# A change to a kernel

A Trainium2 kernel in raw Bass for eight cores. Each change is traced through the code before it is run; then its result is given, and at the end why.

## The inputs

From the reference program:

~~~python
D_MODEL = 1024
BATCH = 8
SEQ = 2048
DEPTH = 2
GRID_W = 64
CTX_LEN = 256
RET_HEADS = 4
RET_DIM = 64
RET_W = RET_HEADS * RET_DIM
RET_CHUNK = 128
MLA_HEADS = 8
MLA_NOPE = 64
MLA_ROPE = 32
MLA_V = 64
MLA_Q_RANK = 256
MLA_KV_RANK = 128
MLA_W = MLA_HEADS * MLA_V
POOL_GROUPS = 4
POOL_WINDOWS = (2, 4, 8, 16)
POOL_W = D_MODEL - RET_W - MLA_W
POOL_GDIM = POOL_W // POOL_GROUPS
MIX_W = RET_W + MLA_W + POOL_W
IN_SIZES = (RET_W, RET_W, RET_W, RET_W, MLA_Q_RANK, MLA_KV_RANK, MLA_ROPE, POOL_W)
IN_W = sum(IN_SIZES)
D_FF = 4 * D_MODEL
Q_BLOCK = 128
ROPE_BASE = 10000.0
EPS = 1e-6
def setup_inputs(seed: int = 0) -> dict:
    key = jax.random.key(seed)
    ks = jax.random.split(key, 20)
    f32 = jnp.float32
    def nrm(k, shape, fan_in):
        return jax.random.normal(k, shape, f32) * (fan_in ** -0.5)
    def gain(k, shape):
        return 1.0 + 0.02 * jax.random.normal(k, shape, f32)
    base = 1.0 - 2.0 ** (-5.0 - jnp.arange(RET_HEADS, dtype=f32))
    logit = jnp.log(base) - jnp.log1p(-base)
    ret_decay_logit = jnp.broadcast_to(logit, (DEPTH, 2, RET_HEADS)) + 0.1 * jax.random.normal(ks[12], (DEPTH, 2, RET_HEADS), f32)
    return {
        "x": jax.random.normal(ks[0], (BATCH, SEQ, D_MODEL), f32),
        "c": jax.random.normal(ks[1], (BATCH, D_MODEL), f32),
        "ctx": jax.random.normal(ks[2], (BATCH, CTX_LEN, D_MODEL), f32),
        "c_ctx": jax.random.normal(ks[3], (D_MODEL,), f32),
        "w_ada": nrm(ks[4], (DEPTH, D_MODEL, 6 * D_MODEL), D_MODEL),
        "b_ada": 0.01 * jax.random.normal(ks[5], (DEPTH, 6 * D_MODEL), f32),
        "norm_mix": gain(ks[6], (DEPTH, D_MODEL)),
        "w_in": nrm(ks[7], (DEPTH, D_MODEL, IN_W), D_MODEL),
        "q_norm": gain(ks[8], (DEPTH, MLA_Q_RANK)),
        "w_uq": nrm(ks[9], (DEPTH, MLA_Q_RANK, MLA_HEADS * (MLA_NOPE + MLA_ROPE)), MLA_Q_RANK),
        "kv_norm": gain(ks[10], (DEPTH, MLA_KV_RANK)),
        "w_ukv": nrm(ks[11], (DEPTH, MLA_KV_RANK, MLA_HEADS * (MLA_NOPE + MLA_V)), MLA_KV_RANK),
        "ret_decay_logit": ret_decay_logit,
        "w_pool": nrm(ks[13], (DEPTH, POOL_GROUPS, POOL_GDIM, POOL_GDIM), POOL_GDIM),
        "pool_scale": 1.0 + 0.1 * jax.random.normal(ks[14], (DEPTH, POOL_W), f32),
        "w_out": nrm(ks[15], (DEPTH, MIX_W, D_MODEL), MIX_W),
        "norm_mlp": gain(ks[16], (DEPTH, D_MODEL)),
        "w_ff1": nrm(ks[17], (DEPTH, D_MODEL, D_FF), D_MODEL),
        "w_ff2": nrm(ks[18], (DEPTH, D_FF, D_MODEL), D_FF),
        "norm_final": gain(ks[19], (D_MODEL,)),
    }
~~~

## The kernel

This version passes the check below. Parts that the changes do not touch are left out, as marked.

~~~python
import numpy as np
from contextlib import ExitStack
import concourse.bass as bass
import concourse.mybir as mybir
from concourse.bass_utils import run_bass_kernel_spmd
F32 = mybir.dt.float32
BF16 = mybir.dt.bfloat16
ALU = mybir.AluOpType
AF = mybir.ActivationFunctionType
AX = mybir.AxisListType
D = 1024
T = 2304
NT = 18
BLK = [(0, 256), (256, 512), (768, 512), (1280, 512), (1792, 512)]
EPS = 1e-6
SCALE_MLA = 96.0 ** -0.5
B_ORDER = [1, 0] + list(range(17, 1, -1))
class Sig:
# ... lines 19 to 21 left out
    def at(self, *key):
        return (self.sem, 0) if Sig.counting else (self.sem, self.n[key])
    def tick(self, *key):
        if Sig.counting:
            assert key not in self.n, key
            self.total += self.step
            self.n[key] = self.total
        else:
            self.told += self.step
            assert self.n[key] == self.told, (key, self.n[key], self.told)
        return self.sem, self.step
class Counting:
    def wait_ge(self, *a, **k):
        return self
    then_inc = matmul = transpose = activation = tensor_tensor = tensor_scalar = tensor_copy = wait_ge
    scalar_tensor_tensor = reduce_sum = reciprocal = memset = affine_select = dma_start = drain = wait_ge
class Arena:
    def __init__(self, nc, base, limit):
        self.nc, self.off, self.limit, self.n = nc, base, limit, 0
    def alloc(self, name, shape, dt, off=None):
        sz = 2 if dt == BF16 else 4
        for s in shape[1:]:
            sz *= s
        sz = (sz + 63) // 64 * 64
        if off is None:
            off = self.off
            self.off += sz
        assert off + sz <= self.limit, "SBUF overflow: %s needs %d at %d" % (name, sz, off)
        self.n += 1
        return self.nc.alloc_sbuf_tensor_at("%s_%d" % (name, self.n), list(shape), dt, offset=off)
# ... lines 52 to 55 left out
def qblocks(l):
    return [0, 1, 2, 3, 4] if l == 0 else [1, 2, 3, 4]
# ... lines 58 to 61 left out
def att_steps(l):
# ... lines 63 to 69 left out
    for qi, bi in enumerate(order):
        jobs = [(bi, h, p) for h in range(8) for p in range(npair(bi))]
# ... lines 72 to 87 left out
def build_nc():
# ... lines 89 to 93 left out
    w_ada_d = din("w_ada", [2, D, 6144])
# ... lines 95 to 120 left out
    def bank(b, p0, p1, c0, c1):
        if b < 4:
            o = 512 * (b % 2)
            return ps2[b // 2][p0:p1, o + c0:o + c1]
        if b < 7:
            return ps1[b - 4][p0:p1, c0:c1]
        return psT32[p0:p1, c0:c1]
    ar = Arena(nc, 16512, 229344)
    X = ar.alloc("X", [128, 8, T], F32)
    H_OFF = ar.off
    H = ar.alloc("H", [128, 8, T], BF16)
    ident = ar.alloc("ident", [128, 128], BF16)
    ones = ar.alloc("ones", [128, 128], BF16)
# ... lines 134 to 140 left out
    A12 = [ar.alloc("A1", [128, 2, 8, 2], F32), ar.alloc("A2", [128, 2, 8, 2], F32)]
    AF_ = ar.alloc("AFin", [128, 8], F32)
# ... lines 143 to 146 left out
    lg = ar.alloc("lg", [128, 2, 2, 4], F32)
    lg2 = ar.alloc("lg2", [128, 2, 2, 2], F32)
    ones2 = ar.alloc("ones2", [128, 128], BF16)
    ecol = ar.alloc("ecol", [128, 2], F32)
    small = ar.alloc("small", [128, 64], F32)
    epsb = ar.alloc("epsb", [128, 4], F32)
    base = ar.off
# ... lines 154 to 160 stand in the diff
    Wg = ar.alloc("Wg", [128, 8, 256], BF16)
    Wout_r = ar.alloc("Wout_r", [128, 2, 1024], BF16)
    rope = [ar.alloc("rope", [128, 2, 512], F32) for _ in range(2)]
    kr = ar.alloc("kr", [128, 2, T], BF16)
    vbt = ar.alloc("vbt", [128, NT, 256], BF16)
    Wvf = ar.alloc("Wvf", [128, 8, 256], F32, off=ar.off)
    Sbf = ar.alloc("Sbf", [128, NT, 2, 2, 64], BF16)
    t1f = [ar.alloc("t1f", [128, 512], F32) for _ in range(2)]
    t2f = [ar.alloc("t2f", [128, 512], F32) for _ in range(2)]
# ... lines 170 to 174 left out
    Sf = [ar.alloc("Sf", [128, 2, 64], F32) for _ in range(4)]
    r1 = ar.off
# ... lines 177 to 180 left out
    vw = [ar.alloc("vw", [128, 512], BF16) for _ in range(4)]
# ... lines 182 to 184 left out
    ar.off = r1
    qr = [ar.alloc("qr", [128, 2, 512], BF16) for _ in range(2)]
    qd = [ar.alloc("qd", [128, 2, 512], BF16) for _ in range(2)]
    sqr = ar.alloc("sqr", [128, 2, 512], BF16)
    mixr = [ar.alloc("mixr", [128, 2, 512], BF16) for _ in range(2)]
    SD = [ar.alloc("SD", [128, 2, 2, 2, 128], BF16) for _ in range(2)]
# ... lines 191 to 193 left out
    ar.off = base
# ... lines 195 to 199 left out
    pooledT = [ar.alloc("pooledT", [64, 4, 128], BF16) for _ in range(2)]
    mixp = [ar.alloc("mixp", [64, 4, 512], BF16) for _ in range(2)]
    QRING = 10
    ar.off = base
    cqn = ar.alloc("cqn", [128, 2, T], BF16)
    ckvn = ar.alloc("ckvn", [128, T], BF16)
    rden = ar.alloc("rden", [128, 512], F32, off=ar.off)
    kpe96 = ar.alloc("kpe96", [128, T], BF16)
    rq = [ar.alloc("rq", [128, 2, 512], F32) for _ in range(2)]
# ... lines 209 to 211 left out
    qpe = ar.alloc("qpe", [128, 2, 512], BF16, off=ar.off)
    Wukv = ar.alloc("Wukv", [128, 1024], BF16)
    Wout_m = ar.alloc("Wout_m", [128, 4, 1024], BF16)
    m1 = ar.off
    Wm1 = ar.alloc("Wm1", [128, 8, 416], BF16)
    Wm2 = ar.alloc("Wm2", [128, 8, 96], BF16)
    sqc = [ar.alloc("sqc", [128, 3, 512], BF16) for _ in range(2)]
    rsc = [ar.alloc("rsc", [128, 2, 512], F32) for _ in range(2)]
    ar.off = m1
    kTm = ar.alloc("kTm", [128, 8, T], BF16, off=H_OFF)
    vaug = ar.alloc("vaug", [128, NT, 4, 192], BF16)
    qTh = [ar.alloc("qTh", [128, 512], BF16) for _ in range(QRING)]
    PT = [ar.alloc("PT", [128, 1024], BF16) for _ in range(3)]
    mixm = [ar.alloc("mixm", [128, 4, 512], BF16) for _ in range(2)]
    ar.off = base
    W1 = [ar.alloc("W1", [128, 8, 512], BF16) for _ in range(3)]
# ... lines 228 to 234 stand in the diff
    x_in = [sig("x_in%d" % c, 16) for c in range(8)]
    const_in = sig("const_in", 16)
    wada_in = [sig("wada_in%d" % i, 16) for i in range(2)]
    wk_in, wq_in, wg_in, woutr_in = sig("wk_in", 16), sig("wq_in", 16), sig("wg_in", 16), sig("woutr_in", 16)
    wvf_in, rtab_in, rope_in = sig("wvf_in", 16), sig("rtab_in", 16), [sig("rope_in%d" % i, 16) for i in range(2)]
    wu_in, wpl_in, woutp_in, bands_in = sig("wu_in", 16), sig("wpl_in", 16), sig("woutp_in", 16), sig("bands_in", 16)
    wm1_in, wm2_in = sig("wm1_in", 16), sig("wm2_in", 16)
    ang_in = [sig("angles_in%d" % i, 16) for i in range(2)]
    wuq_in, wukv_in, woutm_in = sig("wuq_in", 16), sig("wukv_in", 16), sig("woutm_in", 16)
    w1_in = [sig("w1_in%d" % i, 16) for i in range(3)]
    w2_in = [sig("w2_in%d" % i, 16) for i in range(3)]
    out_done = [sig("out_done%d" % i, 16) for i in range(4)]
    consts_set = sig("consts_set")
    small_act, small_dve = sig("small_act"), sig("small_dve")
    ada_mm, mod_set, a_set = sig("ada_mm"), sig("mod_set"), sig("a_set")
    sq_done, ss_done, ln_done, rs_done = sig("sq_done"), sig("ss_done"), sig("ln_done"), sig("rs_done")
    tf_done, h_done = sig("tf_done"), sig("h_done")
# ... lines 252 to 260 left out
    ff1_done, relu_done, h1_done, ff2_done, x2_done = (sig("ff1_done"), sig("relu_done"), sig("h1_done"),
                                                       sig("ff2_done"), sig("x2_done"))
    ost_done = sig("ost_done")
    stage_end = {e: sig("stage_" + e) for e in ("pe", "act", "dve", "pool", "sp")}
    ADA = [(0, j) for j in range(6)] + [(1, j) for j in range(6)]
    adai = {k: i for i, k in enumerate(ADA)}
    NORMS = [(0, 0, range(5)), (0, 1, range(5)), (1, 0, range(5)), (1, 1, range(1, 5)), (2, 0, range(1, 5))]
    norm_blocks = {(l, p): list(b) for l, p, b in NORMS}
    def stage_over(e, name, l, stage):
        e.drain().then_inc(*stage_end[name].tick(l, stage))
        for other in stage_end:
            if other != name:
                e.wait_ge(*stage_end[other].at(l, stage))
    def mod(l, vi, c, w):
        return modT[:, l, vi * 8 + c, w:w + 1]
    def xblk(c, bi):
        t0, n = BLK[bi]
        return X[:, c, t0:t0 + n]
    def xupdate(dve, l, gvi, oc, bi, b):
        n = BLK[bi][1]
        return dve.scalar_tensor_tensor(out=xblk(oc, bi), in0=bank(b, 0, 128, 0, n), scalar=mod(l, gvi, oc, int(bi == 0)),
                                        in1=xblk(oc, bi), op0=ALU.mult, op1=ALU.add)
    def sp_setup(sp):
        for c in range(8):
            sp.dma_start(out=X[:, c, :], in_=xT_d[c * 128:(c + 1) * 128, :]).then_inc(*x_in[c].tick())
        sp.dma_start(out=cc[:, :, :], in_=cc_d.rearrange("p (k w) -> p k w", w=2)).then_inc(*const_in.tick(0))
        sp.dma_start(out=bT[:, :, :], in_=b_ada_d.rearrange("p (l m) -> p l m", l=2)).then_inc(*const_in.tick(1))
        sp.dma_start(out=gmix[:, :, :], in_=gmix_d.rearrange("p (l c) -> p l c", l=2)).then_inc(*const_in.tick(2))
        sp.dma_start(out=gmlp[:, :, :], in_=gmlp_d.rearrange("p (l c) -> p l c", l=2)).then_inc(*const_in.tick(3))
        sp.dma_start(out=gfin[:, :], in_=gfin_d).then_inc(*const_in.tick(4))
        sp.dma_start(out=qn[:, :, :], in_=qn_d.rearrange("p (l c) -> p l c", l=2)).then_inc(*const_in.tick(5))
        sp.dma_start(out=kvn[:, :], in_=kvn_d).then_inc(*const_in.tick(6))
        sp.dma_start(out=psc[:, :, :], in_=psc_d.rearrange("p (l g) -> p l g", l=2)).then_inc(*const_in.tick(7))
        sp.dma_start(out=lgt[:, :], in_=logit_d).then_inc(*const_in.tick(8))
        sp.dma_start(out=ecol[:, :], in_=ecol_d).then_inc(*const_in.tick(9))
        sp.dma_start(out=small[:, 32:34], in_=ecol_d).then_inc(*const_in.tick(10))
    def pool_setup(pool):
# ... lines 298 to 301 left out
        pool.memset(ones[:, :], 1.0).then_inc(*consts_set.tick(2))
        pool.memset(epsb[:, 0:1], 1024.0 * EPS).then_inc(*consts_set.tick(3))
        pool.memset(epsb[:, 1:2], EPS).then_inc(*consts_set.tick(4))
        pool.memset(epsb[:, 2:3], 1.0).then_inc(*consts_set.tick(5))
        pool.memset(epsb[:, 3:4], 0.0).then_inc(*consts_set.tick(6))
    def act_setup(act):
        act.wait_ge(*const_in.at(10))
        act.wait_ge(*consts_set.at(6))
        act.activation(out=small[:, 0:16], in_=cc[:, :, :].rearrange("p k w -> p (k w)"), func=AF.Exp,
                       scale=-1.0).then_inc(*small_act.tick("c"))
        act.activation(out=small[:, 16:32], in_=lgt[:, :], func=AF.Exp, scale=-1.0).then_inc(*small_act.tick("lg0"))
        act.wait_ge(*small_act.at("lg0"))
        act.activation(out=small[:, 16:32], in_=small[:, 16:32], func=AF.Ln,
                       bias=epsb[:, 2:3]).then_inc(*small_act.tick("lg1"))
        act.wait_ge(*small_dve.at("lg"))
    def dve_setup(dve):
        dve.memset(ones2[:, :], 0.0).then_inc(*small_dve.tick("z2"))
        dve.wait_ge(*small_dve.at("z2"))
# ... lines 320 to 323 left out
        dve.tensor_scalar(out=small[:, 0:16], in0=small[:, 0:16], scalar1=1.0, scalar2=None,
                          op0=ALU.add).then_inc(*small_dve.tick("c1"))
        dve.wait_ge(*small_dve.at("c1"))
        dve.reciprocal(out=small[:, 0:16], in_=small[:, 0:16]).then_inc(*small_dve.tick("c2"))
        dve.wait_ge(*small_dve.at("c2"))
        dve.tensor_tensor(out=silc[:, :, :].rearrange("p k w -> p (k w)"), in0=cc[:, :, :].rearrange("p k w -> p (k w)"),
                          in1=small[:, 0:16], op=ALU.mult).then_inc(*small_dve.tick("silc"))
        dve.wait_ge(*small_act.at("lg1"))
        dve.tensor_scalar(out=lg[:, :, :, :].rearrange("p l d h -> p (l d h)"), in0=small[:, 16:32], scalar1=-1.0,
                          scalar2=None, op0=ALU.mult).then_inc(*small_dve.tick("lg0"))
        dve.wait_ge(*small_dve.at("lg0"))
        by_pair = lg[:, :, :, :].rearrange("p l d (a b) -> p l d a b", b=2)
        dve.tensor_copy(out=lg2[0:64, :, :, :], in_=by_pair[0:64, :, :, :, 0])
        dve.tensor_copy(out=lg2[64:128, :, :, :], in_=by_pair[64:128, :, :, :, 1]).then_inc(*small_dve.tick("lg"))
        dve.tensor_scalar(out=AF_[:, :], in0=gfin[:, :], scalar1=32.0, scalar2=None,
# ... lines 339 to 345 stand in the diff
            pool.wait_ge(*ada_mm.at(*ADA[i - 2]))
        pool.dma_start(out=wada_slot(l, j)[:, :, :],
                       in_=w_ada_d[l].rearrange("(k p) n -> p k n", p=128)[:, :, j * 1024:(j + 1) * 1024]
                       ).then_inc(*wada_in[i % 2].tick(l, j))
    def pe_ada(pe, l, j):
        i = adai[l, j]
        pe.wait_ge(*wada_in[i % 2].at(l, j))
        if i == 0:
            pe.wait_ge(*small_dve.at("silc"))
        else:
            pe.wait_ge(*mod_set.at(*ADA[i - 1]))
        slot = wada_slot(l, j)
        for m in range(8):
            for k in range(8):
                ins = pe.matmul(bank(6, 0, 128, m * 2, m * 2 + 2), slot[:, k, m * 128:(m + 1) * 128], silc[:, k, :],
                                start=k == 0, stop=k == 7)
        ins.then_inc(*ada_mm.tick(l, j))
    def dve_ada(dve, l, j):
        dve.wait_ge(*ada_mm.at(l, j))
        dve.tensor_tensor(out=modT[:, l, j * 8:(j + 1) * 8, :],
                          in0=bank(6, 0, 128, 0, 16).rearrange("p (m w) -> p m w", w=2),
                          in1=bc(bT[:, l, j * 8:(j + 1) * 8], 2, [128, 8, 2]), op=ALU.add).then_inc(*mod_set.tick(l, j))
    def dve_ada_scale(dve, l, which):
        A, g, vi = A12[which], (gmix, gmlp)[which], (1, 4)[which]
        dve.wait_ge(*mod_set.at(l, vi))
        dve.tensor_scalar(out=A[:, l, :, :], in0=modT[:, l, vi * 8:(vi + 1) * 8, :], scalar1=1.0, scalar2=32.0,
                          op0=ALU.add, op1=ALU.mult).then_inc(*a_set.tick(l, which, 0))
        dve.wait_ge(*a_set.at(l, which, 0))
        dve.tensor_tensor(out=A[:, l, :, :], in0=A[:, l, :, :], in1=bc(g[:, l, :], 2, [128, 8, 2]),
                          op=ALU.mult).then_inc(*a_set.tick(l, which, 1))
    def pe_norm(pe, l, p):
        bs = norm_blocks[l, p]
        for i, bi in enumerate(bs):
            n = BLK[bi][1]
            pe.wait_ge(*sq_done.at(l, p, bi))
            if i >= 2:
                pe.wait_ge(*ln_done.at(l, p, bs[i - 2]))
            for c in range(8):
                ins = pe.matmul(bank(i % 2, 0, 128, 0, n), ones[:, :], n_sq[i % 2][:, c, 0:n], start=c == 0, stop=c == 7)
            ins.then_inc(*ss_done.tick(l, p, bi))
    def act_norm(act, l, p):
        bs = norm_blocks[l, p]
        if l == 0 and p == 0:
            for c in range(8):
                act.wait_ge(*x_in[c].at())
        for i, bi in enumerate(bs):
            t0, n = BLK[bi]
            if i >= 2:
                act.wait_ge(*ss_done.at(l, p, bs[i - 2]))
            act.activation(out=n_sq[i % 2][:, :, 0:n], in_=X[:, :, t0:t0 + n],
# ... lines 396 to 410 stand in the diff
                act.wait_ge(*tf_done.at(l, p, bi, c))
                act.activation(out=H[:, c, t0:t0 + n], in_=n_tf[c % 2][:, 0:n], func=AF.Identity,
                               bias=mod(l, 3 * p, c, int(bi == 0))).then_inc(*h_done.tick(l, p, bi, c))
    def dve_norm(dve, l, p):
        bs = norm_blocks[l, p]
        dve.wait_ge(*a_set.at(l, p, 1))
        if l == 0 and p == 0:
            for c in range(8):
                dve.wait_ge(*x_in[c].at())
        for i, bi in enumerate(bs):
            n = BLK[bi][1]
            dve.wait_ge(*rs_done.at(l, p, bi))
            for c in range(8):
                if i > 0 or c >= 2:
                    dve.wait_ge(*(h_done.at(l, p, bi, c - 2) if c >= 2 else h_done.at(l, p, bs[i - 1], c + 6)))
                dve.scalar_tensor_tensor(out=n_tf[c % 2][:, 0:n], in0=xblk(c, bi),
                                         scalar=A12[p][:, l, c, int(bi == 0):int(bi == 0) + 1], in1=n_rs[i % 2][:, 0:n],
                                         op0=ALU.mult, op1=ALU.mult).then_inc(*tf_done.tick(l, p, bi, c))
# ... lines 429 to 432 left out
    def slot_b(tb):
        i = B_ORDER.index(tb)
# ... lines 435 to 449 left out
    def sp_ret(sp, l):
        wv = w_in_d[l].rearrange("(k p) n -> p k n", p=128)
        sp.dma_start(out=Wvf[:, :, :], in_=wv[:, :, 512:768]).then_inc(*wvf_in.tick(l))
        sp.dma_start(out=mconst[:, :, :], in_=mconst_d.rearrange("p (a i) -> p a i", a=4)).then_inc(*rtab_in.tick(l, 0))
        sp.dma_start(out=efree[:, :, :], in_=efree_d.rearrange("p (a i) -> p a i", a=2)).then_inc(*rtab_in.tick(l, 1))
        rv = ropeR_d.rearrange("p (a t) -> p a t", a=2)
        for i, (what, bi) in enumerate(RT_USES):
            if i == 2 or i == 3:
                sp.wait_ge(*k_dve.at(l, "t", i - 1, 1))
            elif i == 4:
                sp.wait_ge(*o_dve.at(l, "t", 4, 1))
            elif i == 5:
# ... lines 462 to 464 left out
    def rope_tab(l, what, bi):
        i = RT_USES.index((what, bi)) if (what, bi) in RT_USES else RT_USES.index(("k", bi))
        return rope[RT_BUF[i]], rope_in[RT_BUF[i]].at(l, *RT_USES[i])
    def act_ret_tables(act, l):
        for d_ in range(2):
            ins = act.activation(out=wk2[:, :, d_], in_=lg[:, l, d_, :], func=AF.Exp, scale=ecol[:, d_:d_ + 1])
        ins.then_inc(*rt_act.tick(l, "wk"))
        act.activation(out=G2[:, :, :], in_=lg2[:, l, :, :], func=AF.Exp, scale=128.0).then_inc(*rt_act.tick(l, "G"))
        act.wait_ge(*rtab_in.at(l, 1))
        for h in range(4):
            if h > 0:
                act.wait_ge(*rt_dve.at(l, "M", h - 1))
            act.activation(out=mtmp[:, 0, :], in_=mconst[:, 0, :], func=AF.Exp,
                           scale=lg[:, l, 0, h:h + 1]).then_inc(*rt_act.tick(l, "m0", h))
            act.activation(out=mtmp[:, 1, :], in_=mconst[:, 1, :], func=AF.Exp,
                           scale=lg[:, l, 1, h:h + 1]).then_inc(*rt_act.tick(l, "m1", h))
# ... lines 481 to 484 left out
    def dve_ret_tables(dve, l):
        dve.wait_ge(*rt_act.at(l, "wk"))
        dve.tensor_scalar(out=wk2[:, :, :], in0=wk2[:, :, :], scalar1=0.125, scalar2=None,
                          op0=ALU.mult).then_inc(*rt_dve.tick(l, "wk"))
        dve.wait_ge(*wvf_in.at(l))
        w4 = Wvf[:, :, :].rearrange("p k (h e) -> p (k h) e", h=4)
        dve.reduce_sum(out=vmean[:, :], in_=w4, axis=AX.X).then_inc(*rt_dve.tick(l, "vm"))
        dve.wait_ge(*rt_dve.at(l, "vm"))
        dve.tensor_scalar(out=vmean[:, :], in0=vmean[:, :], scalar1=-1.0 / 64.0, scalar2=None,
                          op0=ALU.mult).then_inc(*rt_dve.tick(l, "vm2"))
# ... lines 495 to 498 left out
        for h in range(4):
            dve.wait_ge(*rt_act.at(l, "m0", h))
            dve.tensor_tensor(out=mtmp[:, 0, :], in0=mtmp[:, 0, :], in1=mconst[:, 2, :],
                              op=ALU.mult).then_inc(*rt_dve.tick(l, "m0", h))
            dve.wait_ge(*rt_act.at(l, "m1", h))
            dve.tensor_tensor(out=mtmp[:, 1, :], in0=mtmp[:, 1, :], in1=mconst[:, 3, :],
                              op=ALU.mult).then_inc(*rt_dve.tick(l, "m1", h))
# ... lines 506 to 508 left out
    def pe_states(pe, l):
        def proj(bi):
            t0, n = BLK[bi]
# ... lines 512 to 529 left out
        for bi in range(5):
# ... lines 531 to 559 left out
        for bi in range(5):
# ... lines 561 to 574 left out
        for bi in (0, 4, 3, 2, 1):
# ... lines 576 to 579 left out
    def dve_rope(dve, sg, l, what, bi, p, ba, out, key):
# ... lines 581 to 583 left out
        else:
# ... lines 585 to 588 left out
            dve.tensor_tensor(out=t2f[p][:, :], in0=bank(ba + 1, 0, 128, 0, n), in1=tab[:, 1, :],
                              op=ALU.mult).then_inc(*sg.tick(l, "t", bi, p))
            dve.wait_ge(*sg.at(l, "t", bi, p))
            ins = dve.tensor_tensor(out=out, in0=t1f[p][:, :], in1=t2f[p][:, :], op=ALU.add)
            if p == 1:
                ins.then_inc(*sg.tick(l, key, bi))
    def dve_states(dve, l):
        def keys(bi):
            t0, n = BLK[bi]
# ... lines 598 to 600 left out
        def values(bi):
            for tb in tiles_of(bi):
# ... lines 603 to 607 left out
                dve.tensor_tensor(out=vw[tb % 4][:, :].rearrange("p (h d e) -> p h d e", h=4, d=2),
                                  in0=bc(pv, 2, [128, 4, 2, 64]), in1=bc(wk2[:, :, :], 3, [128, 4, 2, 64]),
                                  op=ALU.mult).then_inc(*k_dve.tick(l, "vw", tb))
        keys(0)
        values(0)
        for bi in range(5):
# ... lines 614 to 643 left out
    def pe_outs(pe, l):
# ... lines 645 to 653 left out
        def queries(i):
            bi = order[i]
            t0, n = BLK[bi]
# ... lines 657 to 688 left out
        for i, bi in enumerate(order):
            t0, n = BLK[bi]
# ... lines 691 to 742 left out
    def act_outs(act, l):
        order = outs(l)
        def gate(i):
# ... lines 746 to 750 left out
            act.activation(out=both(l2, n), in_=pair(0, n), func=AF.Ln, bias=epsb[:, 1:2],
                           scale=1.0 / 64.0).then_inc(*o_act.tick(l, "l2", bi))
            act.wait_ge(*o_dve.at(l, "cm", bi))
            act.activation(out=both(l2, n), in_=both(l2, n), func=AF.Exp, scale=-1.0).then_inc(*o_act.tick(l, "r", bi))
        for i, bi in enumerate(order):
# ... lines 756 to 813 left out
        for i, bi in enumerate(order):
# ... lines 815 to 848 left out
    def ends(tb):
        t0, n = BLK[blk_of(tb)]
# ... lines 851 to 943 left out
    ANGLES = [("p", bi) for bi in range(1, 5)] + [("q", bi) for bi in range(1, 5)]
    def sp_angles(sp, l, what, bi):
        i = ANGLES.index((what, bi))
        if i >= 2:
            was, b0 = ANGLES[i - 2]
            sp.wait_ge(*(mp_dve.at(l, b0, "r2") if was == "p" else at_dve.at(l, "r1", b0, 1)))
        sp.dma_start(out=rq[i % 2][:, :, :], in_=ropeM_d.rearrange("p (a t) -> p a t", a=2)[:, :, (bi - 1) * 512:bi * 512]
                     ).then_inc(*ang_in[i % 2].tick(l, what, bi))
# ... lines 952 to 955 left out
        for bi in range(1, 5):
            sp_angles(sp, l, "p", bi)
    def pe_mproj(pe, l):
        pe.wait_ge(*wm1_in.at(l))
        pe.wait_ge(*wm2_in.at(l))
        for bi in range(5):
            t0, n = BLK[bi]
# ... lines 963 to 993 left out
    def act_mproj(act, l):
        for bi in range(5):
# ... lines 996 to 1004 left out
            for m in ([0] if need_q else []) + [1]:
# ... lines 1006 to 1008 left out
                act.activation(out=rsc[i2][:, m, 0:n], in_=bank(3 + m, 0, 128, 0, n), func=AF.Ln, bias=epsb[:, 1:2],
                               scale=(1.0 / 256.0, 1.0 / 128.0)[m]).then_inc(*mp_act.tick(l, bi, "ln", m))
                act.wait_ge(*mp_act.at(l, bi, "ln", m))
                act.activation(out=rsc[i2][:, m, 0:n], in_=rsc[i2][:, m, 0:n], func=AF.Exp,
                               scale=-0.5).then_inc(*mp_act.tick(l, bi, "rs", m))
    def dve_mproj(dve, l):
        for bi in range(5):
            t0, n = BLK[bi]
# ... lines 1017 to 1024 left out
            dve.scalar_tensor_tensor(out=ckvn[:, t0:t0 + n], in0=bank(2, 0, 128, 0, n), scalar=kvn[:, l:l + 1],
                                     in1=rsc[i2][:, 1, 0:n], op0=ALU.mult,
                                     op1=ALU.mult).then_inc(*mp_dve.tick(l, bi, "c", 2))
            dve.wait_ge(*mp_pe.at(l, bi, "kp"))
            if bi == 0:
                dve.tensor_copy(out=kpe96[64:96, t0:t0 + n], in_=bank(5, 64, 96, 0, n)).then_inc(*mp_dve.tick(l, bi, "kpe"))
# ... lines 1031 to 1035 left out
            dve.tensor_tensor(out=rt1[64:96, 0:n], in0=bank(5, 64, 96, 0, n), in1=tab[64:96, 0, 0:n],
                              op=ALU.mult).then_inc(*mp_dve.tick(l, bi, "r1"))
            dve.wait_ge(*mp_pe.at(l, bi, "ks"))
            dve.tensor_tensor(out=rt2[64:96, 0:n], in0=bank(6, 64, 96, 0, n), in1=tab[64:96, 1, 0:n],
                              op=ALU.mult).then_inc(*mp_dve.tick(l, bi, "r2"))
# ... lines 1041 to 1052 left out
    def q_freed(l, bi, h):
# ... lines 1054 to 1056 left out
        old = qorder(l)[i // 8]
# ... lines 1058 to 1063 left out
        for bi in qorder(l):
# ... lines 1065 to 1084 left out
    def pe_kv(pe, l):
        pe.wait_ge(*wukv_in.at(l))
        for i, (what, j, bi) in enumerate(KV):
            if i >= 8:
                pe.wait_ge(*kv_out(l, i - 8))
            if what == "k":
                t0, n = BLK[bi]
# ... lines 1092 to 1098 left out
    def act_kv(act, l):
        for i, (what, j, bi) in enumerate(KV):
# ... lines 1101 to 1103 left out
            if what == "k":
                t0, n = BLK[bi]
# ... lines 1106 to 1111 left out
    def dve_kv(dve, l):
        for i, (what, j, bi) in enumerate(KV):
# ... lines 1114 to 1116 left out
            if what == "k":
                t0, n = BLK[bi]
# ... lines 1119 to 1133 left out
    def pe_att(pe, l):
# ... lines 1135 to 1141 left out
        jobs, heads = [], []
        for st in att_steps(l):
            if st[0] == "qa":
                bi, a = st[1:]
                t0, n = BLK[bi]
# ... lines 1147 to 1155 left out
            elif st[0] == "qn":
                bi, j = st[1:]
                t0, n = BLK[bi]
# ... lines 1159 to 1165 left out
            elif st[0] == "s":
# ... lines 1167 to 1171 left out
                if len(jobs) >= 2:
                    pe.wait_ge(*p_done.at(l, *jobs[-2]))
# ... lines 1174 to 1205 left out
    def act_att(act, l):
        act_kv(act, l)
        jobs = []
        for st in att_steps(l):
            if st[0] == "s":
# ... lines 1211 to 1214 left out
                if c >= 3:
                    act.wait_ge(*pv_done.at(l, *jobs[c - 3]))
                jobs.append((bi, h, p))
                act.activation(out=PT[c % 3][:, :].rearrange("p (a i) -> p a i", a=2)[:, :, 0:n],
                               in_=ps2[c % 2][:, :].rearrange("p (a i) -> p a i", a=2)[:, :, 0:n], func=AF.Exp,
                               scale=SCALE_MLA).then_inc(*p_done.tick(l, bi, h, p))
    def dve_att(dve, l):
# ... lines 1222 to 1226 left out
        for st in att_steps(l):
            if st[0] == "qa":
                bi, a = st[1:]
                n = BLK[bi][1]
                if order.index(bi):
                    for h in range(4 * a, 4 * a + 4):
                        dve.wait_ge(*qpe_in[h].at(l, order[order.index(bi) - 1]))
                if not bi:
                    b, _ = side.take("qpe", bi, a)
                    dve.wait_ge(*side_pe.at(l, "qa", bi, a, 0))
                    dve.tensor_copy(out=qpe[:, a, 0:n], in_=bank(b, 0, 128, 0, n)).then_inc(*at_dve.tick(l, "qpe", bi, a))
                    continue
                tab, there = angles(l, "q", bi)
                dve.wait_ge(*there)
                if a or order.index(bi):
                    dve.wait_ge(*(at_dve.at(l, "qpe", bi, 0) if a else at_dve.at(l, "qpe", order[order.index(bi) - 1], 1)))
                for s, t in ((0, rt1), (1, rt2)):
                    b, _ = side.take("r%d" % s, bi, a)
                    dve.wait_ge(*side_pe.at(l, "qa", bi, a, s))
                    dve.tensor_tensor(out=t[:, 0:n], in0=bank(b, 0, 128, 0, n), in1=tab[:, s, 0:n],
                                      op=ALU.mult).then_inc(*at_dve.tick(l, "r%d" % s, bi, a))
# ... lines 1248 to 1250 left out
            elif st[0] == "qn":
                bi, j = st[1:]
                n = BLK[bi][1]
                b, _ = side.take("qn", bi, j)
# ... lines 1255 to 1260 left out
            elif st[0] == "fin":
                bi, h = st[1:]
                n = BLK[bi][1]
                qi = order.index(bi)
# ... lines 1265 to 1269 left out
                if qi >= 2 and h == 0:
                    dve.wait_ge(*side_pe.at(l, "w", order[qi - 2], 7))
                dve.tensor_tensor(out=mixm[qi % 2][o0:o0 + 64, h // 2, 0:n], in0=bank(4 + h % 2, o0, o0 + 64, 0, n),
                                  in1=rden[o0:o0 + 64, 0:n], op=ALU.mult).then_inc(*at_dve.tick(l, "mix", bi, h))
            elif st[0] == "w":
                bi, oc = st[1:]
# ... lines 1276 to 1286 stand in the diff
                           in_=w_ff1_d[l].rearrange("(k p) n -> p k n", p=128)[:, :, g * 512:(g + 1) * 512]
                           ).then_inc(*w1_in[s].tick(l, g))
            pool.dma_start(out=W2[s][:, :, :],
                           in_=w_ff2_d[l, g * 512:(g + 1) * 512, :].rearrange("(k p) n -> p k n", p=128)
# ... lines 1291 to 1387 stand in the diff
            t0, n = BLK[bi]
# ... lines 1389 to 1395 stand in the diff
        pe.wait_ge(*consts_set.at(6))
        for l in range(2):
# ... lines 1398 to 1408 stand in the diff
            pe_pool(pe, l)
            stage_over(pe, "pe", l, "pool")
            pe_mproj(pe, l)
# ... lines 1412 to 1427 stand in the diff
            stage_over(act, "act", l, "ret")
            act_pool(act, l)
            stage_over(act, "act", l, "pool")
            act_mproj(act, l)
# ... lines 1432 to 1442 stand in the diff
            if l == 0:
# ... lines 1444 to 1455 stand in the diff
            stage_over(dve, "dve", l, "ret")
            dve_pool(dve, l)
            stage_over(dve, "dve", l, "pool")
            dve_mproj(dve, l)
# ... lines 1460 to 1477 stand in the diff
            stage_over(pool, "pool", l, "pool")
            pool_mproj(pool, l)
            pool_att(pool, l)
# ... lines 1481 to 1493 stand in the diff
            sp_mproj(sp, l)
# ... lines 1495 to 1503 stand in the diff
    with stack:
        block = stack.enter_context(nc.Block())
        block.tensor(pe_program)
        block.scalar(act_program)
        block.vector(dve_program)
        block.gpsimd(pool_program)
        block.sync(sp_program)
    return nc
def _consts():
# ... lines 1513 to 1528 left out
    for wi, w in enumerate((2, 4, 8, 16)):
# ... lines 1530 to 1603 left out
~~~

## The check

Each version is built for the chip and then run in the instruction-level simulator with its race detector on. The run must end, and the outputs must be finite and agree with the reference within bounds. A version can fail by a data race, a semaphore race, a deadlock, NaN or inf, wrong values, a read of memory that it has not written, or a refusal by the build. The simulator fills memory that was never written with NaN and refuses most reads of bytes that still belong to an earlier tile.

## Change 1, to the kernel above

~~~diff
--- before.py
+++ after.py
@@ -154,7 +154,6 @@
     n_sq = [ar.alloc("sq", [128, 8, 512], BF16) for _ in range(2)]
     n_rs = [ar.alloc("rs", [128, 512], F32) for _ in range(2)]
     n_tf = [ar.alloc("tmpf", [128, 512], F32) for _ in range(2)]
-    n_ost = [ar.alloc("ost", [128, 512], F32) for _ in range(4)]
     wada0 = [ar.alloc("wada", [128, 8, 1024], BF16) for _ in range(2)]
     ar.off = base
     WqA = ar.alloc("WqA", [128, 8, 512], BF16)
@@ -228,7 +227,11 @@
     W2 = [ar.alloc("W2", [128, 4, 1024], BF16) for _ in range(3)]
     rl = [ar.alloc("rl", [128, 512], F32) for _ in range(2)]
     h1 = [ar.alloc("h1", [128, 4, 512], BF16) for _ in range(2)]
-    wada1 = [ar.alloc("wada", [128, 8, 1024], BF16) for _ in range(2)]
+    m_sq = ar.alloc("sq", [128, 8, 512], BF16)
+    m_rs = [ar.alloc("rs", [128, 512], F32) for _ in range(2)]
+    m_tf = [ar.alloc("tmpf", [128, 512], F32) for _ in range(2)]
+    wada1 = ar.alloc("wada", [128, 8, 1024], BF16, off=ar.off)
+    ost = [ar.alloc("ost", [128, 512], F32) for _ in range(4)]
     stack = ExitStack()
     def sig(name, step=1):
         return Sig(stack.enter_context(nc.semaphore(name)), step)
@@ -339,7 +342,7 @@
                           op0=ALU.mult).then_inc(*small_dve.tick("afin"))
         dve.wait_ge(*consts_set.at(6))
     def wada_slot(l, j):
-        return (wada0 if l == 0 else wada1)[adai[l, j] % 2]
+        return wada0[j % 2] if l == 0 else wada1
     def pool_ada(pool, l, j):
         i = adai[l, j]
         if j >= 2:
@@ -396,15 +399,12 @@
                            func=AF.Square).then_inc(*sq_done.tick(l, p, bi))
             act.wait_ge(*ss_done.at(l, p, bi))
             if i >= 2:
-                done = tf_done.at(l, p, bs[i - 2], 7) if l < 2 else ost_done.at(bs[i - 2], 7)
-                act.wait_ge(*done)
+                act.wait_ge(*tf_done.at(l, p, bs[i - 2], 7))
             act.activation(out=n_rs[i % 2][:, 0:n], in_=bank(i % 2, 0, 128, 0, n), func=AF.Ln,
                            bias=epsb[:, 0:1]).then_inc(*ln_done.tick(l, p, bi))
             act.wait_ge(*ln_done.at(l, p, bi))
             act.activation(out=n_rs[i % 2][:, 0:n], in_=n_rs[i % 2][:, 0:n], func=AF.Exp,
                            scale=-0.5).then_inc(*rs_done.tick(l, p, bi))
-            if l == 2:
-                continue
             if i == 0:
                 act.wait_ge(*mod_set.at(l, 3 * p))
             for c in range(8):
@@ -1276,11 +1276,28 @@
                 b, _ = side.take("x", bi, oc)
                 dve.wait_ge(*side_pe.at(l, "w", bi, oc))
                 xupdate(dve, l, 2, oc, bi, b).then_inc(*at_dve.tick(l, "x", bi, oc))
+    def mlp_jobs(l):
+        return [(g, bi) for g in range(8) for bi in qblocks(l)]
+    def norm_seq():
+        return ([(0, 1, bi) for bi in range(5)] + [(1, 0, bi) for bi in range(5)] + [(1, 1, bi) for bi in range(1, 5)]
+                + [(2, 0, bi) for bi in range(1, 5)])
+    def norm_prev(key, back=1):
+        i = norm_seq().index(key)
+        return norm_seq()[i - back] if i >= back else None
+    def ahead(l, k):
+        return (l, 1, qblocks(l)[k]) if k < len(qblocks(l)) else None
+    def behind(l, k):
+        jobs = mlp_jobs(l)
+        return (l + 1, 0, jobs[k][1]) if 0 <= k < len(jobs) and jobs[k][0] == 7 else None
     def pool_mlp(pool, l):
         for g in range(8):
             s = g % 3
-            if l == 0 and 1 <= g <= 6:
-                pool_ada(pool, 1, g - 1)
+            if l == 0 and g < 6:
+                if g:
+                    pool.wait_ge(*ada_mm.at(1, g - 1))
+                pool.dma_start(out=wada1[:, :, :],
+                               in_=w_ada_d[1].rearrange("(k p) n -> p k n", p=128)[:, :, g * 1024:(g + 1) * 1024]
+                               ).then_inc(*wada_in[g % 2].tick(1, g))
             if g >= 3:
                 pool.wait_ge(*ff2_done.at(l, g - 3, 4, 7))
             pool.dma_start(out=W1[s][:, :, :],
@@ -1291,97 +1308,168 @@
                            ).then_inc(*w2_in[s].tick(l, g))
     def mlp_uses(l):
         out = []
-        for g in range(8):
-            for bi in qblocks(l):
-                out += [relu_done.at(l, g, bi, f) for f in range(4)]
-                out += [x2_done.at(l, g, bi, oc) for oc in range(8)]
+        jobs = mlp_jobs(l)
+        for k in range(len(jobs) + 1):
+            if k < len(jobs):
+                out += [relu_done.at(l, *jobs[k], f) for f in range(4)]
+            if k:
+                out += [x2_done.at(l, *jobs[k - 1], oc) for oc in range(8)]
         return out
+    def bank_of(l, k, second, i):
+        return (12 * k + 4 + i if second else 4 * k + 8 * max(k - 1, 0) + i) % 6
+    def pe_norm_block(pe, key):
+        n = BLK[key[2]][1]
+        pe.wait_ge(*sq_done.at(*key))
+        if norm_prev(key):
+            pe.wait_ge(*ln_done.at(*norm_prev(key)))
+        for c in range(8):
+            ins = pe.matmul(bank(7, 0, 128, 0, n), ones[:, :], m_sq[:, c, 0:n], start=c == 0, stop=c == 7)
+        ins.then_inc(*ss_done.tick(*key))
+    def act_norm_squares(act, key):
+        l, p, bi = key
+        t0, n = BLK[bi]
+        if norm_prev(key):
+            act.wait_ge(*ss_done.at(*norm_prev(key)))
+        if p == 0:
+            act.wait_ge(*x2_done.at(l - 1, 7, bi, 7))
+        act.activation(out=m_sq[:, :, 0:n], in_=X[:, :, t0:t0 + n], func=AF.Square).then_inc(*sq_done.tick(*key))
+    def act_norm_root(act, key):
+        l, p, bi = key
+        n = BLK[bi][1]
+        rs = m_rs[norm_seq().index(key) % 2]
+        act.wait_ge(*ss_done.at(*key))
+        old = norm_prev(key, 2)
+        if old:
+            act.wait_ge(*(tf_done.at(*old, 7) if old[0] < 2 else ost_done.at(old[2], 7)))
+        act.activation(out=rs[:, 0:n], in_=bank(7, 0, 128, 0, n), func=AF.Ln, bias=epsb[:, 0:1]).then_inc(*ln_done.tick(*key))
+        act.wait_ge(*ln_done.at(*key))
+        act.activation(out=rs[:, 0:n], in_=rs[:, 0:n], func=AF.Exp, scale=-0.5).then_inc(*rs_done.tick(*key))
+    def act_norm_shift(act, key):
+        l, p, bi = key
+        t0, n = BLK[bi]
+        if l == 2:
+            return
+        for c in range(8):
+            act.wait_ge(*tf_done.at(*key, c))
+            act.activation(out=H[:, c, t0:t0 + n], in_=m_tf[c % 2][:, 0:n], func=AF.Identity,
+                           bias=mod(l, 3 * p, c, int(bi == 0))).then_inc(*h_done.tick(*key, c))
+    def dve_norm_block(dve, key):
+        l, p, bi = key
+        n = BLK[bi][1]
+        rs = m_rs[norm_seq().index(key) % 2]
+        dve.wait_ge(*rs_done.at(*key))
+        old = norm_prev(key)
+        for c in range(8):
+            if l == 2:
+                was = (bi, c - 4) if c >= 4 else (old[2], c + 4) if old[0] == 2 else None
+                if was:
+                    dve.wait_ge(*out_done[c % 4].at(*was))
+                dve.scalar_tensor_tensor(out=ost[c % 4][:, 0:n], in0=xblk(c, bi), scalar=AF_[:, c:c + 1], in1=rs[:, 0:n],
+                                         op0=ALU.mult, op1=ALU.mult).then_inc(*ost_done.tick(bi, c))
+                continue
+            if c >= 2:
+                dve.wait_ge(*h_done.at(*key, c - 2))
+            elif old:
+                dve.wait_ge(*h_done.at(*old, c + 6))
+            dve.scalar_tensor_tensor(out=m_tf[c % 2][:, 0:n], in0=xblk(c, bi),
+                                     scalar=A12[p][:, l, c, int(bi == 0):int(bi == 0) + 1], in1=rs[:, 0:n],
+                                     op0=ALU.mult, op1=ALU.mult).then_inc(*tf_done.tick(*key, c))
     def pe_mlp(pe, l):
+        jobs = mlp_jobs(l)
         uses = mlp_uses(l)
-        u = it = 0
-        for g in range(8):
-            s = g % 3
-            if l == 0 and 1 <= g <= 6:
-                pe_ada(pe, 1, g - 1)
-            pe.wait_ge(*w1_in[s].at(l, g))
-            for bi in qblocks(l):
+        u = 0
+        pe_norm_block(pe, ahead(l, 0))
+        for k in range(len(jobs) + 2):
+            if ahead(l, k + 1):
+                pe_norm_block(pe, ahead(l, k + 1))
+            if k < len(jobs):
+                g, bi = jobs[k]
                 t0, n = BLK[bi]
-                hb = h1[it % 2]
-                it += 1
+                if bi == qblocks(l)[0]:
+                    if l == 0 and 1 <= g <= 6:
+                        pe_ada(pe, 1, g - 1)
+                    pe.wait_ge(*w1_in[g % 3].at(l, g))
+                if g == 0:
+                    pe.wait_ge(*h_done.at(l, 1, bi, 7))
                 for f in range(4):
                     if u >= 6:
                         pe.wait_ge(*uses[u - 6])
-                    for k in range(8):
-                        ins = pe.matmul(bank(u % 6, 0, 128, 0, n), W1[s][:, k, f * 128:(f + 1) * 128], H[:, k, t0:t0 + n],
-                                        start=k == 0, stop=k == 7)
+                    for c in range(8):
+                        ins = pe.matmul(bank(u % 6, 0, 128, 0, n), W1[g % 3][:, c, f * 128:(f + 1) * 128], H[:, c, t0:t0 + n],
+                                        start=c == 0, stop=c == 7)
                     ins.then_inc(*ff1_done.tick(l, g, bi, f))
                     u += 1
+            if behind(l, k - 2):
+                pe_norm_block(pe, behind(l, k - 2))
+            if 1 <= k <= len(jobs):
+                g, bi = jobs[k - 1]
+                n = BLK[bi][1]
+                pe.wait_ge(*h1_done.at(l, g, bi, 3))
                 if bi == qblocks(l)[0]:
-                    pe.wait_ge(*w2_in[s].at(l, g))
+                    pe.wait_ge(*w2_in[g % 3].at(l, g))
                 for oc in range(8):
-                    if u >= 6:
-                        pe.wait_ge(*uses[u - 6])
+                    pe.wait_ge(*uses[u - 6])
                     for f in range(4):
-                        if oc == 0:
-                            pe.wait_ge(*h1_done.at(l, g, bi, f))
-                        ins = pe.matmul(bank(u % 6, 0, 128, 0, n), W2[s][:, f, oc * 128:(oc + 1) * 128], hb[:, f, 0:n],
-                                        start=f == 0, stop=f == 3)
+                        ins = pe.matmul(bank(u % 6, 0, 128, 0, n), W2[g % 3][:, f, oc * 128:(oc + 1) * 128],
+                                        h1[(k - 1) % 2][:, f, 0:n], start=f == 0, stop=f == 3)
                     ins.then_inc(*ff2_done.tick(l, g, bi, oc))
                     u += 1
     def act_mlp(act, l):
-        u = 0
-        prev = []
-        for g in range(8):
-            for bi in qblocks(l):
+        jobs = mlp_jobs(l)
+        act_norm_squares(act, ahead(l, 0))
+        act_norm_root(act, ahead(l, 0))
+        for k in range(len(jobs) + 2):
+            if ahead(l, k + 1):
+                act_norm_squares(act, ahead(l, k + 1))
+            if ahead(l, k):
+                act_norm_shift(act, ahead(l, k))
+            if ahead(l, k + 1):
+                act_norm_root(act, ahead(l, k + 1))
+            if k < len(jobs):
+                g, bi = jobs[k]
                 n = BLK[bi][1]
                 for f in range(4):
                     act.wait_ge(*ff1_done.at(l, g, bi, f))
-                    if len(prev) >= 2:
-                        act.wait_ge(*h1_done.at(*prev[-2]))
-                    prev.append((l, g, bi, f))
-                    act.activation(out=rl[f % 2][:, 0:n], in_=bank(u % 6, 0, 128, 0, n),
+                    was = (*jobs[k], f - 2) if f >= 2 else (*jobs[k - 1], f + 2) if k else None
+                    if was:
+                        act.wait_ge(*h1_done.at(l, *was))
+                    act.activation(out=rl[f % 2][:, 0:n], in_=bank(bank_of(l, k, 0, f), 0, 128, 0, n),
                                    func=AF.Relu).then_inc(*relu_done.tick(l, g, bi, f))
-                    u += 1
-                u += 8
+            if behind(l, k - 2):
+                act_norm_root(act, behind(l, k - 2))
+                act_norm_shift(act, behind(l, k - 2))
+            if behind(l, k - 1):
+                act_norm_squares(act, behind(l, k - 1))
     def dve_mlp(dve, l):
-        u = it = 0
-        done = []
-        for g in range(8):
-            if l == 0 and 1 <= g <= 6:
-                dve_ada(dve, 1, g - 1)
-                if g == 6:
-                    dve_ada_scale(dve, 1, 0)
-                    dve_ada_scale(dve, 1, 1)
-            for bi in qblocks(l):
+        jobs = mlp_jobs(l)
+        dve_norm_block(dve, ahead(l, 0))
+        for k in range(len(jobs) + 2):
+            if ahead(l, k + 1):
+                dve_norm_block(dve, ahead(l, k + 1))
+            if k < len(jobs):
+                g, bi = jobs[k]
                 n = BLK[bi][1]
-                hb = h1[it % 2]
-                it += 1
-                if len(done) >= 2:
-                    dve.wait_ge(*ff2_done.at(l, *done[-2], 7))
-                done.append((g, bi))
+                if l == 0 and 1 <= g <= 6 and bi == qblocks(l)[0]:
+                    dve_ada(dve, 1, g - 1)
+                    if g == 6:
+                        dve_ada_scale(dve, 1, 0)
+                        dve_ada_scale(dve, 1, 1)
+                if k >= 2:
+                    dve.wait_ge(*ff2_done.at(l, *jobs[k - 2], 7))
                 for f in range(4):
                     dve.wait_ge(*relu_done.at(l, g, bi, f))
-                    dve.tensor_tensor(out=hb[:, f, 0:n], in0=rl[f % 2][:, 0:n], in1=rl[f % 2][:, 0:n],
+                    dve.tensor_tensor(out=h1[k % 2][:, f, 0:n], in0=rl[f % 2][:, 0:n], in1=rl[f % 2][:, 0:n],
                                       op=ALU.mult).then_inc(*h1_done.tick(l, g, bi, f))
-                    u += 1
+            if behind(l, k - 2):
+                dve_norm_block(dve, behind(l, k - 2))
+            if 1 <= k <= len(jobs):
+                g, bi = jobs[k - 1]
                 for oc in range(8):
                     dve.wait_ge(*ff2_done.at(l, g, bi, oc))
                     if g:
                         dve.wait_ge(*x2_done.at(l, g - 1, bi, oc))
-                    xupdate(dve, l, 5, oc, bi, u % 6).then_inc(*x2_done.tick(l, g, bi, oc))
-                    u += 1
-    def dve_final(dve):
-        bs = norm_blocks[2, 0]
-        dve.wait_ge(*small_dve.at("afin"))
-        for i, bi in enumerate(bs):
-            n = BLK[bi][1]
-            dve.wait_ge(*rs_done.at(2, 0, bi))
-            for c in range(8):
-                if i > 0 or c >= 4:
-                    dve.wait_ge(*(out_done[c % 4].at(bi, c - 4) if c >= 4 else out_done[c % 4].at(bs[i - 1], c + 4)))
-                dve.scalar_tensor_tensor(out=n_ost[c % 4][:, 0:n], in0=xblk(c, bi), scalar=AF_[:, c:c + 1],
-                                         in1=n_rs[i % 2][:, 0:n], op0=ALU.mult,
-                                         op1=ALU.mult).then_inc(*ost_done.tick(bi, c))
+                    xupdate(dve, l, 5, oc, bi, bank_of(l, k, 1, oc) if k < len(jobs) else bank_of(l, k, 1, oc - 4)
+                            ).then_inc(*x2_done.tick(l, g, bi, oc))
     def sp_final(sp):
         bs = norm_blocks[2, 0]
         for bi in bs:
@@ -1389,7 +1477,7 @@
             for c in range(8):
                 sp.wait_ge(*ost_done.at(bi, c))
                 sp.dma_start(out=outT_d[c * 128:(c + 1) * 128, t0 - 256:t0 - 256 + n],
-                             in_=n_ost[c % 4][:, 0:n]).then_inc(*out_done[c % 4].tick(bi, c))
+                             in_=ost[c % 4][:, 0:n]).then_inc(*out_done[c % 4].tick(bi, c))
         for i in range(4):
             sp.wait_ge(*out_done[i].at(bs[-1], 4 + i))
     def pe_program(pe):
@@ -1398,11 +1486,10 @@
             if l == 0:
                 pe_ada(pe, 0, 0)
                 pe_ada(pe, 0, 1)
-            pe_norm(pe, l, 0)
-            if l == 0:
+                pe_norm(pe, l, 0)
                 for j in range(2, 6):
                     pe_ada(pe, 0, j)
-            stage_over(pe, "pe", l, "norm1")
+                stage_over(pe, "pe", l, "norm1")
             pe_states(pe, l)
             pe_outs(pe, l)
             stage_over(pe, "pe", l, "ret")
@@ -1412,16 +1499,14 @@
             stage_over(pe, "pe", l, "proj")
             pe_att(pe, l)
             stage_over(pe, "pe", l, "att")
-            pe_norm(pe, l, 1)
-            stage_over(pe, "pe", l, "norm2")
             pe_mlp(pe, l)
             stage_over(pe, "pe", l, "mlp")
-        pe_norm(pe, 2, 0)
     def act_program(act):
         act_setup(act)
         for l in range(2):
-            act_norm(act, l, 0)
-            stage_over(act, "act", l, "norm1")
+            if l == 0:
+                act_norm(act, l, 0)
+                stage_over(act, "act", l, "norm1")
             act_ret_tables(act, l)
             act_states(act, l)
             act_outs(act, l)
@@ -1432,11 +1517,8 @@
             stage_over(act, "act", l, "proj")
             act_att(act, l)
             stage_over(act, "act", l, "att")
-            act_norm(act, l, 1)
-            stage_over(act, "act", l, "norm2")
             act_mlp(act, l)
             stage_over(act, "act", l, "mlp")
-        act_norm(act, 2, 0)
     def dve_program(dve):
         dve_setup(dve)
         for l in range(2):
@@ -1444,12 +1526,11 @@
                 dve_ada(dve, 0, 0)
                 dve_ada(dve, 0, 1)
                 dve_ada_scale(dve, 0, 0)
-            dve_norm(dve, l, 0)
-            if l == 0:
+                dve_norm(dve, l, 0)
                 for j in range(2, 6):
                     dve_ada(dve, 0, j)
                 dve_ada_scale(dve, 0, 1)
-            stage_over(dve, "dve", l, "norm1")
+                stage_over(dve, "dve", l, "norm1")
             dve_ret_tables(dve, l)
             dve_states(dve, l)
             dve_outs(dve, l)
@@ -1460,18 +1541,15 @@
             stage_over(dve, "dve", l, "proj")
             dve_att(dve, l)
             stage_over(dve, "dve", l, "att")
-            dve_norm(dve, l, 1)
-            stage_over(dve, "dve", l, "norm2")
             dve_mlp(dve, l)
             stage_over(dve, "dve", l, "mlp")
-        dve_final(dve)
     def pool_program(pool):
         pool_setup(pool)
         for l in range(2):
             if l == 0:
                 for j in range(6):
                     pool_ada(pool, 0, j)
-            stage_over(pool, "pool", l, "norm1")
+                stage_over(pool, "pool", l, "norm1")
             pool_ret(pool, l)
             stage_over(pool, "pool", l, "ret")
             pool_pool(pool, l)
@@ -1481,13 +1559,13 @@
             stage_over(pool, "pool", l, "proj")
             pool_ones(pool, l)
             stage_over(pool, "pool", l, "att")
-            stage_over(pool, "pool", l, "norm2")
             pool_mlp(pool, l)
             stage_over(pool, "pool", l, "mlp")
     def sp_program(sp):
         sp_setup(sp)
         for l in range(2):
-            stage_over(sp, "sp", l, "norm1")
+            if l == 0:
+                stage_over(sp, "sp", l, "norm1")
             sp_ret(sp, l)
             stage_over(sp, "sp", l, "ret")
             stage_over(sp, "sp", l, "pool")
@@ -1495,9 +1573,9 @@
             stage_over(sp, "sp", l, "proj")
             sp_att(sp, l)
             stage_over(sp, "sp", l, "att")
-            stage_over(sp, "sp", l, "norm2")
+            if l == 1:
+                sp_final(sp)
             stage_over(sp, "sp", l, "mlp")
-        sp_final(sp)
     for walk in (pe_program, act_program, dve_program, pool_program, sp_program):
         walk(Counting())
     Sig.counting = False
~~~

### Trace

1. The diff in order.
   - `n_ost` goes. `wada1` becomes one buffer. `m_sq`, `m_rs`, `m_tf` and `ost` are new in the MLP region.
   - `wada_slot` follows the single `wada1`.
   - `act_norm` loses its `l == 2` branches.
   - New helpers: `mlp_jobs`, `norm_seq`, `norm_prev`, `ahead`, `behind`, `bank_of`.
   - `pool_mlp` loads `wada1` at g = 0..5, with `wada_in[g % 2]`.
   - `mlp_uses` and `pe_mlp` delay the second matmul by one job.
   - Norm blocks run inside the MLP on bank 7. `act_mlp` and `dve_mlp` follow, with `bank_of` naming the PSUM banks.
   - `dve_final` goes. `sp_final` moves before the last "mlp" stage end. Stages "norm2" and layer 1's "norm1" go.

2. Space. W1 and W2 take 3·8192 bytes each, rl 4096 and h1 8192, together 61440. The old `wada1` pair added 32768, giving 94208. Now m_sq adds 8192, m_rs 4096, m_tf 4096 and wada1 16384, again 94208. `wada1` is placed with `off=ar.off`, so `ost` (8192 bytes) lies on its first half. `wada1` is used only in layer 0's MLP and `ost` only for l == 2 keys, in layer 1's MLP. `stage_over(... "mlp")` lies between. The region ends where it ended before.

3. Does the single `wada1` deadlock? Pool at g waits `ada_mm.at(1, g - 1)`, then loads. PE runs `pe_ada(pe, 1, g - 1)` at the first block of g, before `w1_in[g % 3].at(l, g)`. The slice it needs was issued by pool at g−1. For g = 1: slice 0 was issued at g = 0, `ada_mm(1,0)` follows, then pool issues slice 1 and W1[1]. The chain advances. The index also agrees: adai[1, j] = 6 + j, so i % 2 = j % 2.

4. Norm order. In layer 0's MLP, `ahead` gives (0,1,0..4) and `behind` gives (1,0,0..4). In layer 1 they give (1,1,1..4), then (2,0,1..4). That equals `norm_seq`, so each `norm_prev` key ticks earlier. `m_sq` is reused after `ss_done` of the previous key, bank 7 after its `ln_done`, and `m_rs` after `tf_done` or `ost_done` two keys back. Bank 6 serves ada and banks 0 to 5 serve the MLP, so bank 7 stays apart.

5. Removed waits: `a_set`, `mod_set` and "afin". For l = 0, p = 1, and for l = 1, p = 1, stage ends with `drain` lie between writer and reader. For (1,0), A1 is written by DVE at g = 6. Later DVE ticks `h1_done`, PE waits for it, and DVE waits `ff2_done`, all before `dve_norm_block` of (1,0,0). The ACT bias read follows `tf_done` from the same engine. `AF_` is written in the setup, many drains earlier. These orders hold.

6. X and H. The square of (l+1,0,bi) waits `x2_done.at(l - 1, 7, bi, 7)` (with l the key's layer), the last tick of that block. That update follows ff2 on PE, which follows ff1's reads of H, so H may be overwritten. In the ahead direction, ff1 at g = 0 waits `h_done.at(l, 1, bi, 7)`, and the first xupdate of the block follows from that.

7. Bank numbering on PE: `u` counts every use and the bank is `u % 6`. Trip k = 0: ff1 of job 0 takes u = 0..3. Trip k = 1: ff1 of job 1 takes u = 4..7, then ff2 of job 0 takes u = 8..15, banks 2,3,4,5,0,1,2,3. Trip k = 2: ff1 takes u = 16..19 and ff2 starts at u = 20, bank 2. In general ff1 starts at 4k + 8·max(k−1, 0) and ff2 at 4(k+1) + 8(k−1) = 12k − 4.

8. Does `bank_of` agree? Its first form is `4 * k + 8 * max(k - 1, 0) + i`: 0, 4, 16 for k = 0, 1, 2. It matches PE, so ACT reads the right banks. Its second form is `12 * k + 4 + i`: for k = 1, i = 0 that is 16, bank 4, while PE wrote u = 8, bank 2. For k = 2 it is 28, bank 4, against u = 20, bank 2.

9. Could the tail or another line compensate? At k = len(jobs) there is no ff1, so PE starts at 12k − 8, bank 4. DVE uses `bank_of(l, k, 1, oc - 4)` = 12k + oc, bank 0. The offset is 8 in every trip, that is two banks modulo 6. No line restores it, because DVE has no counter of its own any more.

10. What orders the wrong read? At k = 1, DVE waits `ff2_done.at(l, 0, 0, 0)` (u = 8) and reads bank 4, columns 0..255, in `xupdate`. PE's next writer of bank 4 is u = 10, which is oc = 2 of the same job. Before it, PE waits `uses[4]`, which is `relu_done` of job 1, f = 0, an ACT tick. For u = 9 it waits `uses[3]`, also a relu tick. Neither depends on `x2_done` of oc = 0. So after u = 8 completes, PE may write bank 4 at columns 0..255 while DVE reads the same columns and partitions. Nothing orders the two.

11. The hardware meaning. The Trainium skill's PSUM page states that a TensorE write and a VectorE read of one bank and quadrant at once raise a collision and that the hardware does not arbitrate, so semaphores must guard the bank. Here the guard covers bank 2 and the access goes to bank 4. Likewise oc = 1 reads bank 5, which PE rewrites at u = 11 after only `uses[5]`, a relu tick.

12. Values as well: even without overlap, bank 4 holds job 1's ff1 result or oc 2's product, so X for oc 0 would be updated with the wrong tensor. That is finite and wrong, but it can only be judged at the end of the run.

13. Other endings. The sequence makes progress: the waits of PE, ACT and DVE at k = 0 and 1 name ticks that come earlier in the partner's order, so no deadlock appears. Banks 0 to 5 have all been written by ff1 or ff2, or by earlier stages, when DVE reads them, so no unwritten read is expected. The new operands are one PSUM input plus SBUF on VectorE, and PSUM read by ScalarE, both legal.

14. Weighing. The wrong constant in `bank_of` is certain on every schedule. Its first consequence in the first MLP trip is an unordered PE write and DVE read of bank 4, which the race detector should report before any comparison of outputs. Wrong values rank second. The forecast is a data race.

Verdict before the run: it fails with a data race (chance of passing: 2 in 100).

### Result

The version deadlocked.

~~~text
DeadlockException: Deadlock detected!
simulate(): machine quiescent with 5 timeline(s) still parked — deadlock:
  Core 0: ACT waits for DVE, DVE waits for ACT.
  Core 0: ACT is stuck at I-16753 (EventSemaphore, just before kernel.py:1436): h1_done (Sem187) is 0 and must be >= 1. DVE I-20535 (TensorTensor, kernel.py:1461) would add 1, but comes 13 instructions after I-20522, where DVE is stuck; 287 more instructions would add to it.
  Core 0: DVE is stuck at I-20522 (EventSemaphore, just before kernel.py:1374): h_done (Sem151) is 48 and must be >= 49. ACT I-16761 (Activation, kernel.py:1354) would add 1, but comes 8 instructions after I-16753, where ACT is stuck; 103 more instructions would add to it.
  Core 0: SP is stuck at I-24592 (EventSemaphore): stage_pe (Sem191) is 5 and must be >= 6. PE I-8662 (Drain, just after kernel.py:1326) would add 1, but comes 3537 instructions after I-5125, where PE is stuck; 5 more instructions would add to it.
  Core 0: PL is stuck at I-24298 (EventSemaphore, just before kernel.py:1298): ada_mm (Sem143) is 6 and must be >= 7. PE I-5531 (Matmult, kernel.py:363) would add 1, but comes 406 instructions after I-5125, where PE is stuck; 5 more instructions would add to it.
  Core 0: PE is stuck at I-5125 (EventSemaphore, just before kernel.py:1326): sq_done (Sem146) is 7 and must be >= 8. ACT I-16759 (Activation, kernel.py:1335) would add 1, but comes 6 instructions after I-16753, where ACT is stuck; 15 more instructions would add to it.
~~~

## Trying a fix

ACT waits for `h1_done` of job 0, f = 0, and DVE waits for `h_done` 49. The first norm ticks 40 and key (0,1,0) ticks 8, so 49 is (0,1,1), c = 0. In trip 0 DVE runs `dve_norm_block(dve, ahead(l, k + 1))`, whose c = 2 needs that tick. ACT shifts only `ahead(l, k)` in trip 0, then relu f = 2 needs DVE's `h1_done`, which comes after the norm block. PE waits for `sq_done` 8, a knock-on. Change 1's DVE `k + 1` set it off. DVE must scale the key that ACT shifts in the same trip. Moving DVE keeps ACT's early `root`. Steps 8 and 9 already show the hidden bank fault: the second form of `bank_of` needs 12k − 4.

~~~diff
--- before.py
+++ after.py
@@ -1317,5 +1317,5 @@
         return out
     def bank_of(l, k, second, i):
-        return (12 * k + 4 + i if second else 4 * k + 8 * max(k - 1, 0) + i) % 6
+        return (12 * k - 4 + i if second else 4 * k + 8 * max(k - 1, 0) + i) % 6
     def pe_norm_block(pe, key):
         n = BLK[key[2]][1]
@@ -1443,8 +1443,7 @@
     def dve_mlp(dve, l):
         jobs = mlp_jobs(l)
-        dve_norm_block(dve, ahead(l, 0))
         for k in range(len(jobs) + 2):
-            if ahead(l, k + 1):
-                dve_norm_block(dve, ahead(l, k + 1))
+            if ahead(l, k):
+                dve_norm_block(dve, ahead(l, k))
             if k < len(jobs):
                 g, bi = jobs[k]
~~~

In trip k both engines now handle key k, whose `rs_done` came one trip earlier, before any relu that needs DVE. Tick order and space stay the same. DVE reads banks from 12k − 4, and the tail gives 12k − 8, both as PE writes them. The behind blocks already pair in one trip. The remaining risk is a fault behind these two, such as bank 7 or the shared `ost` region in left-out lines. A pass is likely. Chance of passing: 85 in 100.

The patched version passed the check.

The pass confirms that the cycle is gone; the patched version was not run on a chip. The patch cures the fault. "DVE must scale the key that ACT shifts in the same trip" is too strong: moving the DVE block after the h1 loop is another place. The patch gives up DVE's first two scalings of the next key ahead of its squares of `rl`. The `bank_of` hunk was not tested alone. The forecast's "left-out lines" is wrong for `ost`, whose lines are printed.

## Why change 1 failed

The rule comes from the code: each engine meets its waits in program order, so two engines that release each other's double buffers need compatible orders. Here `m_tf` is freed by ACT and `rl` by DVE. Before the change, `act_norm` and `dve_norm` formed a stage of their own, "norm2", and no relu stood between a scaling and its shift. A chip would hang too: the Trainium skill's page on hangs names an unsatisfiable set of semaphore waits as a cause.

The trace in hindsight. Step 13 went wrong: it says the waits "at k = 0 and 1 name ticks that come earlier in the partner's order", without walking ACT and DVE side by side. Step 4 compared only the order of keys, not the place of the blocks among relus and squares. Listing trip 0 would have shown it: ACT squares, shift (0,1,0), root (0,1,1), relus; DVE norm (0,1,1), then h1.

Steps 7 to 10 recount correctly. That fault is real in the failing version, but the first `xupdate` of `dve_mlp` comes at k = 1, which DVE never reached, so no run shows the race. Step 14 wrongly placed it in the first trip and ranked it first. The patched version does not have it: its `bank_of` starts at 12k − 4, which is 8 at k = 1, and with `oc - 4` at 12k − 8 in the tail.

To carry over. When norm blocks are interleaved with another double-buffered loop on two engines, write out both engines' instruction order for the first trip and check that no release of one ring stands behind a wait for a tick that the partner gives only after it has that release. Do this before ranking any fault that lies later in the run.
